# A change to a kernel

A Trainium2 kernel in Tile for eight cores. Each change is traced through the code before it is run; then its result is given, and at the end why.

## The inputs

From the reference program:

~~~python
D_MODEL = 1024
BATCH = 1
SEQ = 2048
DEPTH = 1
N_MIXERS = 3
EPS = 1e-6
CONV_WIDTH = 3
E_CONV = 2 * D_MODEL
HEAD_DIM = 64
ATT_HEADS = D_MODEL // HEAD_DIM
E_ATT = ATT_HEADS * HEAD_DIM
DILATION_PATTERNS = ((128, 1), (512, 4), (2048, 16))
N_DIL_GROUPS = len(DILATION_PATTERNS)
ATT_BLOCK = 128
REL_BUCKETS = 32
REL_MAX_DIST = 2048
NEG_INF = -1e30
E_SSM = D_MODEL
SSM_GROUP = 16
SSM_GROUPS = E_SSM // SSM_GROUP
SSM_STATE = 64
DT_MIN = 0.001
DT_MAX = 0.1
kernel_name = 'hybrid_conv_dilattn_s5_adaln_trunk'
_drawn_inputs = setup_float32
def setup_float32(seed: int = 0) -> dict:
    key = jax.random.key(0)
    ks = iter(jax.random.split(key, 64))
    def nrm(shape, scale):
        return jax.random.normal(next(ks), shape, jnp.float32) * scale
    D = D_MODEL
    inp = {}
    inp['x'] = nrm((BATCH, SEQ, D), 1.0)
    inp['c'] = nrm((BATCH, D), 1.0)
    inp['rel_bias'] = nrm((REL_BUCKETS, N_DIL_GROUPS * ATT_HEADS), 0.1)
    inp['final_g'] = 1.0 + nrm((D,), 0.01)
    def ada(prefix):
        inp[prefix + 'ada_w'] = nrm((D, 3 * D), 0.5 * D ** -0.5)
        inp[prefix + 'ada_b'] = nrm((3 * D,), 0.01)
    def conv_layer(prefix):
        ada(prefix)
        inp[prefix + 'w_in'] = nrm((D, 4 * E_CONV), D ** -0.5)
        inp[prefix + 'conv_w'] = nrm((CONV_WIDTH, E_CONV), CONV_WIDTH ** -0.5)
        inp[prefix + 'conv_b'] = nrm((E_CONV,), 0.01)
        inp[prefix + 'w_out'] = nrm((E_CONV, D), E_CONV ** -0.5)
    conv_layer('l0_')
    ada('l1_')
    inp['l1_w_in'] = nrm((D, (3 * N_DIL_GROUPS + 1) * E_ATT), D ** -0.5)
    inp['l1_w_out'] = nrm((E_ATT, D), E_ATT ** -0.5)
    ada('l2_')
    inp['l2_w_in'] = nrm((D, 2 * E_SSM), D ** -0.5)
    inp['l2_log_dt'] = jax.random.uniform(next(ks), (SSM_GROUPS,), jnp.float32, math.log(DT_MIN), math.log(DT_MAX))
    inp['l2_lambda_re'] = -0.5 + nrm((SSM_GROUPS, SSM_STATE), 0.01)
    inp['l2_lambda_im'] = math.pi * jnp.arange(SSM_STATE, dtype=jnp.float32)[None, :] + nrm((SSM_GROUPS, SSM_STATE), 0.01)
    inp['l2_b_re'] = nrm((SSM_GROUPS, SSM_STATE, SSM_GROUP), (2 * SSM_GROUP) ** -0.5)
    inp['l2_b_im'] = nrm((SSM_GROUPS, SSM_STATE, SSM_GROUP), (2 * SSM_GROUP) ** -0.5)
    inp['l2_c_re'] = nrm((SSM_GROUPS, SSM_GROUP, SSM_STATE), SSM_STATE ** -0.5)
    inp['l2_c_im'] = nrm((SSM_GROUPS, SSM_GROUP, SSM_STATE), SSM_STATE ** -0.5)
    inp['l2_d_skip'] = nrm((E_SSM,), 1.0)
    inp['l2_w_glu'] = nrm((E_SSM, E_SSM), E_SSM ** -0.5)
    inp['l2_b_glu'] = nrm((E_SSM,), 0.01)
    inp['l2_w_out'] = nrm((E_SSM, D), E_SSM ** -0.5)
    conv_layer('l3_')
    return inp
def setup_float32(seed=0):
    import zlib
    import numpy as np
    out = dict(_drawn_inputs(seed))
    spreads = {}
    factors = {'final_g': 35.599, 'l0_ada_b': 5.339, 'l0_conv_b': 26.422}
    for name, (base, spread) in spreads.items():
        noise = np.random.default_rng([zlib.crc32(name.encode()), seed]).standard_normal(out[name].shape)
        drawn = base * np.exp(spread * noise) if base else spread * noise
        out[name] = jnp.asarray(drawn.astype(out[name].dtype))
    for name, factor in factors.items():
        out[name] = (out[name] * factor).astype(out[name].dtype)
    return out
def setup_inputs():
    return {k: jnp.asarray(v).astype(jnp.bfloat16) for k, v in setup_float32(0).items()}
~~~

## The kernel

This version passes the check below.

~~~python
import numpy as np
import concourse.bass as bass
import concourse.tile as tile
from concourse import mybir
from concourse.libnrt import get_dma_mask_from_physical, logical_to_physical_core_id, PhysicalAddress
ACT = mybir.ActivationFunctionType
ALU = mybir.AluOpType
ENG = mybir.EngineType
BF = mybir.dt.bfloat16
F32 = mybir.dt.float32
GROUPS = [list(range(8))]
D, S, E = 1024, 2048, 2048
ROWS = S // 8
HALO = 2
NH = ROWS + HALO
KT = D // 128
ET = E // 128
EPS = 1e-6
CW = 256
NL = CW // 128
NARM = 512
EARLY_W = 2
SUBS = ((0, 64), (64, 64), (128, 32), (160, 32), (192, 32), (224, 32))
HC = 16
def input_shard_spec():
    return {"l0_ada_w": (None, ("core_a", "core_b", "hbm")), "l0_ada_b": (("core_a", "core_b", "hbm"),)}
def kernel(tc, ins, outs):
    nc = tc.nc
    x, c, fg = ins["x"], ins["c"], ins["final_g"]
    ada_w, ada_b = ins["l0_ada_w"], ins["l0_ada_b"]
    w_in, conv_w, conv_b, w_out = ins["l0_w_in"], ins["l0_conv_w"], ins["l0_conv_b"], ins["l0_w_out"]
    xf = x[0]
    outf = outs[0][0]
    mask_d = nc.inline_tensor(np.repeat((np.arange(8) > 0).astype(np.float32)[:, None], 128, axis=1), "mask_c")
    def after(inst, *deps):
        for d in deps:
            tc.add_manual_dep(inst.ins, d.ins.name, mybir.DependencyInfo(mybir.DependencyClass.Sync, mybir.DependencyReason.DATA), reason="queue order")
    with (
        tc.tile_pool(name="const", bufs=1) as cp,
        tc.tile_pool(name="wts", bufs=4) as wp,
        tc.tile_pool(name="work", bufs=2) as kp,
        tc.tile_pool(name="psum", bufs=8, space=bass.MemoryType.PSUM) as pp,
    ):
        def ps():
            return pp.tile([128, 512], F32, name="ps", tag="ps")
        zero = cp.tile([128, 512], BF, name="zero")
        ones = cp.tile([1, 128], BF, name="ones")
        dum = cp.tile([1, 2], F32, name="dum")
        eps_t = cp.tile([128, 1], F32, name="eps_t")
        ident = cp.tile([128, 128], BF, name="ident")
        b16 = cp.tile([16, 2, 8], F32, name="b16")
        c_sb = cp.tile([8, 128], BF, name="c_sb")
        ada_sb = cp.tile([128, KT, 384], BF, name="ada_sb")
        adb_sb = cp.tile([1, 384], BF, name="adb_sb")
        x_sb = cp.tile([128, 2, D], BF, name="x_sb")
        xh_sb = cp.tile([16, 128], BF, name="xh_sb")
        mask = cp.tile([128, 1], F32, name="mask")
        rows_sb = cp.tile([64, 128], BF, name="rows_sb")
        wo = cp.tile([128, ET, D], BF, name="wo")
        g_q = {64: cp.tile([128, 512], BF, name="g_q64"), 32: cp.tile([128, 256], BF, name="g_q32")}
        sc = cp.tile([128, 8], BF, name="sc")
        mine = cp.tile([1, 384], BF, name="mine")
        every = cp.tile([1, 8, 384], BF, name="every")
        ss = cp.tile([128, 2], F32, name="ss")
        sh = cp.tile([16, 1], F32, name="sh")
        sd = cp.tile([128, 2], F32, name="sd")
        shd = cp.tile([16, 1], F32, name="shd")
        rs = cp.tile([128, 2], F32, name="rs")
        rsh = cp.tile([16, 1], F32, name="rsh")
        junk = cp.tile([128, D], BF, name="junk")
        junk2 = cp.tile([128, D], BF, name="junk2")
        xn = cp.tile([128, 2, D], BF, name="xn")
        xhn = cp.tile([16, 128], BF, name="xhn")
        xhT = cp.tile([128, HALO, KT], F32, name="xhT")
        modc = cp.tile([128, 2, KT], F32, name="modc")
        hT = cp.tile([128, KT, HC + ROWS], BF, name="hT")
        t1 = cp.tile([128, HALO, KT], F32, name="t1")
        cv = cp.tile([128, 64], F32, name="cv")
        gate_bc = cp.tile([128, D], BF, name="gate_bc")
        yT = cp.tile([128, ET, ROWS], BF, name="yT")
        gats = [cp.tile([128, 8, D * r // 128], BF, name=f"gat{i}") for i, (_, r) in enumerate(SUBS)]
        mg = {r: cp.tile([128, 128], F32, name=f"mg{r}") for r in (64, 32)}
        with tc.manual_schedule(engines={ENG.PE, ENG.Activation, ENG.DVE, ENG.Pool, ENG.SP}):
            nc.vector.memset(zero[:], 0.0)
            nc.vector.memset(dum[:], 1.0)
            nc.vector.memset(ones[:], 1.0)
            nc.vector.memset(eps_t[:], EPS)
            nc.gpsimd.memset(ident[:], 1.0)
            nc.gpsimd.affine_select(out=ident[:], in_=ident[:], pattern=[[-1, 128]], compare_op=ALU.is_equal, fill=0.0, base=0, channel_multiplier=1)
            nc.gpsimd.memset(b16[:], 1.0)
            nc.gpsimd.affine_select(out=b16[:], in_=b16[:], pattern=[[-8, 2], [0, 8]], compare_op=ALU.is_ge, fill=0.0, base=0, channel_multiplier=1)
            nc.gpsimd.affine_select(out=b16[:], in_=b16[:], pattern=[[8, 2], [0, 8]], compare_op=ALU.is_ge, fill=0.0, base=7, channel_multiplier=-1)
            pid = nc.sync.partition_id()
            nc.scalar.dma_start(out=c_sb[:], in_=c[0].rearrange("(k p) -> k p", p=128))
            adv = ada_w.rearrange("(k p) n -> p k n", p=128)
            for h in range(2):
                nc.scalar.dma_start(out=ada_sb[:, 4 * h:4 * h + 4], in_=adv[:, 4 * h:4 * h + 4])
            nc.scalar.dma_start(out=adb_sb[:], in_=ada_b.rearrange("(o n) -> o n", o=1))
            hrow = nc.sync.snap((pid * ROWS + (S - HALO)) % S)
            nc.sync.dma_start(out=x_sb[:, 0, :], in_=xf[bass.ds(pid * ROWS, 128), :])
            nc.sync.dma_start(out=x_sb[:, 1, :], in_=xf[bass.ds(pid * ROWS + 128, 128), :])
            nc.sync.dma_start(out=xh_sb[:], in_=xf[bass.ds(hrow, HALO), :].rearrange("h (k p) -> (h k) p", p=128))
            nc.sync.dma_start(out=mask[:], in_=mask_d[bass.ds(pid, 1), :].rearrange("o p -> p o"))
            nc.scalar.activation(dum[:, 0:1], dum[:, 0:1], ACT.Silu)
            pw = ps()
            def spin(n):
                for _ in range(n):
                    nc.tensor.matmul(pw[:], lhsT=zero[:, 0:128], rhs=zero[:], start=True, stop=True)
            spin(3)
            wv = w_in.rearrange("(k p) (q e) -> p k q e", p=128, q=4)
            w_tiles = []
            late = []
            def load_chunk(j):
                wt = wp.tile([128, KT, 4, CW], BF, name="wt", tag="wt")
                sl = slice(j * CW, (j + 1) * CW)
                if j == 0:
                    for k in range(KT):
                        i = nc.sync.dma_start(out=wt[:, k], in_=wv[:, k, :, sl])
                        if k >= EARLY_W:
                            late.append(i)
                else:
                    for q in range(4):
                        nc.sync.dma_start(out=wt[:, :, q, :], in_=wv[:, :, q, sl])
                w_tiles.append(wt)
            load_chunk(0)
            nc.sync.dma_start(out=rows_sb[0:48, :], in_=conv_w.rearrange("t (e p) -> (t e) p", p=128))
            nc.sync.dma_start(out=rows_sb[48:64, :], in_=conv_b.rearrange("(e p) -> e p", p=128))
            load_chunk(1)
            load_chunk(2)
            load_chunk(3)
            for r in (64, 32):
                n = D * r // 128
                for q in range(128 // r):
                    nc.sync.dma_start(out=g_q[r][q * r:(q + 1) * r, :], in_=fg[q * n:(q + 1) * n].rearrange("(o n) -> o n", o=1).broadcast_to([r, n]))
            wov = w_out.rearrange("(e p) d -> p e d", p=128)
            def load_wo(h):
                nc.sync.dma_start(out=wo[:, 4 * h:4 * h + 4, :], in_=wov[:, 4 * h:4 * h + 4, :])
            for j in range(4, E // CW):
                if j in (5, 7):
                    load_wo((j - 5) // 2)
                load_chunk(j)
            load_wo(2)
            load_wo(3)
            pc = ps()
            pcb = pc[:].bitcast(BF)
            nc.tensor.transpose(pcb[:, 0:8], c_sb[:], ident[0:8, 0:8])
            nc.scalar.activation(sc[:], pcb[:, 0:8], ACT.Silu)
            nc.scalar.activation(dum[:, 1:2], dum[:, 0:1], ACT.Sqrt)
            spin(3)
            pm = ps()
            for k in range(KT):
                nc.tensor.matmul(pm[0:1, 0:384], lhsT=sc[:, k:k + 1], rhs=ada_sb[:, k], start=(k == 0), stop=False)
                if k == KT // 2 - 1:
                    spin(3)
            nc.tensor.matmul(pm[0:1, 0:384], lhsT=ones[0:1, 0:1], rhs=adb_sb[:], start=False, stop=True)
            psh, ph, pmod = ps(), ps(), ps()
            pts = [ps(), ps()]
            def transpose(t):
                for k in range(KT):
                    c0 = (k % 4) * ROWS + t * 128
                    nc.tensor.transpose(pts[k // 4][:].bitcast(BF)[:, c0:c0 + 128], xn[:, t, k * 128:(k + 1) * 128], ident[:])
            nc.vector.scalar_tensor_tensor(junk[:], x_sb[:, 0, :], 1.0, x_sb[:, 0, :], op0=ALU.mult, op1=ALU.mult, accum_out=ss[:, 0:1])
            nc.scalar.activation(sd[:, 0:1], ss[:, 0:1], ACT.Sqrt, bias=eps_t[:], scale=1.0 / D)
            nc.scalar.activation(junk2[:], x_sb[:, 1, :], ACT.Square, accum_out=ss[:, 1:2])
            nc.scalar.activation(sd[:, 1:2], ss[:, 1:2], ACT.Sqrt, bias=eps_t[:], scale=1.0 / D)
            nc.vector.tensor_copy(mine[:], pm[0:1, 0:384])
            with tc.collective(replica_groups=GROUPS, shared_outs=[every[:]], sems=1) as cc:
                (recv,) = cc.sems
                inc = cc.remote_dma_broadcast_einops(every[:], mine[:], remote_sem=recv, repeat="R p n -> S p R n")
                trig = cc.last_trigger
                cc.wait_inc(recv, inc, acquire=[every[:]])
            for i in late:
                after(i, trig)
            nc.vector.reciprocal(rs[:, 0:1], sd[:, 0:1])
            nc.vector.tensor_scalar(xn[:, 0, :], x_sb[:, 0, :], rs[:, 0:1], None, op0=ALU.mult)
            spin(2)
            transpose(0)
            nc.vector.scalar_tensor_tensor(junk[0:16, 0:128], xh_sb[:], 1.0, xh_sb[:], op0=ALU.mult, op1=ALU.mult, accum_out=sh[:])
            nc.tensor.matmul(psh[0:16, 0:1], lhsT=b16[:].rearrange("p a b -> p (a b)"), rhs=sh[:], start=True, stop=True)
            nc.scalar.activation(shd[:], psh[0:16, 0:1], ACT.Sqrt, bias=eps_t[0:16, :], scale=1.0 / D)
            ev = every[:].rearrange("p r n -> p (r n)")
            for k in range(KT):
                for j in range(2):
                    nc.tensor.matmul(pmod[:, j * KT + k:j * KT + k + 1], lhsT=ev[0:1, j * D + k * 128:j * D + (k + 1) * 128], rhs=ones[0:1, 0:1], start=True, stop=True)
            nc.vector.reciprocal(rs[:, 1:2], sd[:, 1:2])
            nc.vector.tensor_scalar(xn[:, 1, :], x_sb[:, 1, :], rs[:, 1:2], None, op0=ALU.mult)
            transpose(1)
            pmv = pmod[:, 0:16].rearrange("p (j k) -> p j k", j=2)
            shm = cp.tile([128, KT], F32, name="shm")
            nc.vector.tensor_scalar(modc[:, 1], pmv[:, 1], 1.0, None, op0=ALU.add)
            nc.vector.tensor_copy(modc[:, 0], pmv[:, 0])
            nc.vector.reciprocal(rsh[:], shd[:])
            nc.vector.tensor_scalar(xhn[:], xh_sb[:], rsh[:, 0:1], None, op0=ALU.mult)
            phb = ph[:].bitcast(BF)
            nc.tensor.transpose(phb[:, 0:16], xhn[:], ident[0:16, 0:16])
            def bc(ap):
                return ap.unsqueeze(1).broadcast_to([128, HALO, KT])
            for k in range(KT):
                src = pts[k // 4][:].bitcast(BF)[:, (k % 4) * ROWS:(k % 4 + 1) * ROWS]
                if k < 4:
                    nc.vector.tensor_scalar(hT[:, k, HC:], src, modc[:, 1, k:k + 1], modc[:, 0, k:k + 1], op0=ALU.mult, op1=ALU.add)
                else:
                    nc.scalar.activation(hT[:, k, HC:], src, ACT.Identity, bias=modc[:, 0, k:k + 1], scale=modc[:, 1, k:k + 1])
                if k == 0:
                    nc.vector.tensor_scalar(shm[:], modc[:, 0], mask[:, 0:1], None, op0=ALU.mult)
                    nc.vector.tensor_scalar(xhT[:], phb[:, 0:16].rearrange("p (h k) -> p h k", h=HALO), mask[:, 0:1], None, op0=ALU.mult)
                    nc.vector.tensor_tensor(t1[:], xhT[:], bc(modc[:, 1]), op=ALU.mult)
                    nc.vector.tensor_tensor(hT[:, :, HC - HALO:HC].rearrange("p k h -> p h k"), t1[:], bc(shm[:]), op=ALU.add)
            nc.scalar.activation(dum[:, 1:2], dum[:, 0:1], ACT.Silu)
            def finish(e, pu, pgc, pgz):
                gcs = kp.tile([128, NH], F32, name="gcs")
                nc.scalar.copy(gcs[:], pgc[:, 0:NH])
                v = kp.tile([128, NH], F32, name="v")
                nc.vector.tensor_tensor(v[:], pu[:, 0:NH], gcs[:], op=ALU.mult)
                t0 = kp.tile([128, ROWS], F32, name="t0")
                nc.scalar.activation(t0[:], v[:, 0:ROWS], ACT.Identity, bias=cv[:, 48 + e:49 + e], scale=cv[:, e:e + 1])
                t1_ = kp.tile([128, ROWS], F32, name="t1_")
                nc.vector.scalar_tensor_tensor(t1_[:], v[:, 1:1 + ROWS], cv[:, 16 + e:17 + e], t0[:], op0=ALU.mult, op1=ALU.add)
                t2_ = kp.tile([128, ROWS], BF, name="t2_")
                nc.vector.scalar_tensor_tensor(t2_[:], v[:, 2:2 + ROWS], cv[:, 32 + e:33 + e], t1_[:], op0=ALU.mult, op1=ALU.add)
                sz = kp.tile([128, ROWS], F32, name="sz")
                nc.scalar.activation(sz[:], pgz[:, ROWS:2 * ROWS], ACT.Silu)
                gz = kp.tile([128, ROWS], BF, name="gz")
                nc.vector.tensor_tensor(gz[:], pgz[:, 0:ROWS], sz[:], op=ALU.mult)
                nc.vector.tensor_tensor(yT[:, e, :], gz[:], t2_[:], op=ALU.mult)
            def gate_wo(e0, e1):
                for e in range(e0, e1):
                    nc.vector.tensor_tensor(wo[:, e, :], wo[:, e, :], gate_bc[:], op=ALU.mult)
            def mm(dst, wt, k, q, l, start, stop, cols, **kw):
                nc.tensor.matmul(dst, lhsT=wt[:, k, q, l * 128:(l + 1) * 128], rhs=hT[:, k, cols], start=start, stop=stop, **kw)
            gates = {9: (0, 2), 10: (2, 4), 12: (4, 6), 13: (6, 8), 14: (8, 12), 15: (14, 16)}
            full, body = slice(HC - HALO, HC + ROWS), slice(HC, HC + ROWS)
            for j in range(E // CW):
                wt = w_tiles[j]
                if j == 0:
                    banks = [(ps(), ps(), ps()) for _ in range(NL)]
                    for k in range(KT):
                        a, z = k == 0, k == KT - 1
                        for l in range(NL):
                            pu, pgc, pgz = banks[l]
                            mm(pu[:, 0:NH], wt, k, 0, l, a, z, full)
                            mm(pgc[:, 0:NH], wt, k, 1, l, a, z, full)
                            mm(pgz[:, 0:ROWS], wt, k, 2, l, a, z, body)
                            mm(pgz[:, ROWS:], wt, k, 3, l, False, z, body, skip_group_check=True)
                    cvp = ps()
                    cvb = cvp[:].bitcast(BF)
                    nc.tensor.transpose(cvb[:, 0:64], rows_sb[0:64, :], ident[0:64, 0:64])
                    nc.vector.tensor_copy(cv[:], cvb[:, 0:64])
                    for l in range(NL):
                        finish(l, *banks[l])
                else:
                    for l in range(NL):
                        pu, pgc, pgz = ps(), ps(), ps()
                        for q, dst, cols in ((0, pu[:, 0:NH], full), (1, pgc[:, 0:NH], full), (2, pgz[:, 0:ROWS], body), (3, pgz[:, ROWS:], body)):
                            for k in range(KT):
                                mm(dst, wt, k, q, l, k == 0, k == KT - 1, cols)
                        e = j * NL + l
                        if e == 15:
                            gate_wo(12, 14)
                        finish(e, pu, pgc, pgz)
                        if e in gates:
                            gate_wo(*gates[e])
                if j == 2:
                    for r in (64, 32):
                        g = 128 // r
                        first = mg[r][:, 0:r]
                        nc.gpsimd.tensor_copy(first, ident[:, 0:r])
                        for b in range(1, g):
                            nc.gpsimd.tensor_tensor(first, first, ident[:, b * r:(b + 1) * r], op=ALU.add)
                        for b in range(1, g):
                            nc.gpsimd.tensor_copy(mg[r][:, b * r:(b + 1) * r], first)
                if j == 3:
                    for h in range(2):
                        pg = ps()
                        nc.tensor.matmul(pg[:], lhsT=ones[0:1, :], rhs=ev[0:1, 2 * D + h * 512:2 * D + (h + 1) * 512], start=True, stop=True)
                        nc.scalar.copy(gate_bc[:, h * 512:(h + 1) * 512], pg[:])
            nc.scalar.activation(dum[:, 1:2], dum[:, 0:1], ACT.Sqrt)
            def project(i, mid):
                r0, r = SUBS[i]
                t, c0 = r0 // 128, r0 % 128
                g, n = 128 // r, D * r // 128
                po = ps()
                for e in range(-1, ET):
                    if e == 6 and mid is not None:
                        mid()
                    for q in range(g):
                        lhsT = ident[:, c0:c0 + r] if e < 0 else yT[:, e, r0:r0 + r]
                        rhs = x_sb[:, t, q * n:(q + 1) * n] if e < 0 else wo[:, e, q * n:(q + 1) * n]
                        nc.tensor.matmul(po[q * r:(q + 1) * r, 0:n], lhsT=lhsT, rhs=rhs, start=(e < 0), stop=(e == ET - 1))
                s0 = cp.tile([128, 1], F32, name=f"s0_{i}")
                og = cp.tile([128, n], F32, name=f"og_{i}")
                nc.scalar.activation(junk2[:, 0:n], po[:, 0:n], ACT.Square, accum_out=s0[:])
                nc.vector.tensor_tensor(og[:], po[:, 0:n], g_q[r][:], op=ALU.mult)
                def scale():
                    st = cp.tile([128, 1], F32, name=f"st_{i}")
                    rstd = cp.tile([128, 1], F32, name=f"rstd_{i}")
                    pq = ps()
                    nc.tensor.matmul(pq[:, 0:1], lhsT=mg[r][:], rhs=s0[:, 0:1], start=True, stop=True)
                    nc.scalar.activation(st[:], pq[:, 0:1], ACT.Sqrt, bias=eps_t[:], scale=1.0 / D)
                    nc.vector.reciprocal(rstd[:], st[:])
                    nc.vector.tensor_scalar(gats[i][:, 0, :], og[:], rstd[:, 0:1], None, op0=ALU.mult)
                return scale
            mid = None
            for i in range(len(SUBS)):
                mid = project(i, mid)
            mid()
        outv = outf.rearrange("(k s) d -> s k d", s=ROWS)
        slots = [g[:, 1:8, :] for g in gats]
        with tc.collective(replica_groups=GROUPS, shared_outs=slots, sems=len(SUBS)) as cc:
            for arm in tc.SwitchCoreId([ENG.Pool, ENG.SP], n=NARM):
                rank = arm.logical % 8
                phys = [logical_to_physical_core_id(arm.logical - rank + k, arm.node_id_4, trn_type="TRN2") for k in range(8)]
                if rank == 0:
                    inc = sum(bin(get_dma_mask_from_physical(p, phys[0])).count("1") for p in phys[1:])
                    cc.wait_entry_barrier(synchronizes=slots)
                    for i, (r0, r) in enumerate(SUBS):
                        n = D * r // 128
                        cc.wait_inc(cc.sems[i], inc, acquire=[slots[i]])
                        for q in range(128 // r):
                            nc.sync.dma_start(out=outv[r0:r0 + r, :, q * n:(q + 1) * n], in_=gats[i][q * r:(q + 1) * r])
                else:
                    pa = PhysicalAddress.from_phys(phys[0])
                    m = get_dma_mask_from_physical(phys[rank], phys[0])
                    for i in range(len(SUBS)):
                        cc.remote_dma(gats[i][:, rank, :], gats[i][:, 0, :], remote_sem=cc.sems[i], pid=pa.pnc, routing_id=pa.rid, dma_engine_mask=m)
~~~

## The check

Each version is built for the chip and then run in the instruction-level simulator with its race detector on. The run must end, and the outputs must be finite and agree with the reference within bounds. A version can fail by a data race, a semaphore race, a deadlock, NaN or inf, wrong values, a read of memory that it has not written, or a refusal by the build. The simulator fills memory that was never written with NaN and refuses most reads of bytes that still belong to an earlier tile. Tile gives a tile its slot at its first write; tiles of one tag take their slots in the order in which the code first writes them, while other ready work may be reordered; a deadlock over slots is found when the kernel is built.

## Change 1, to the kernel above

~~~diff
--- before.py
+++ after.py
@@ -79,7 +79,7 @@
         gate_bc = cp.tile([128, D], BF, name="gate_bc")
         yT = cp.tile([128, ET, ROWS], BF, name="yT")
         gats = [cp.tile([128, 8, D * r // 128], BF, name=f"gat{i}") for i, (_, r) in enumerate(SUBS)]
-        mg = {r: cp.tile([128, 128], F32, name=f"mg{r}") for r in (64, 32)}
+        mg = {r: cp.tile([128, r], F32, name=f"mg{r}") for r in (64, 32)}
         with tc.manual_schedule(engines={ENG.PE, ENG.Activation, ENG.DVE, ENG.Pool, ENG.SP}):
             nc.vector.memset(zero[:], 0.0)
             nc.vector.memset(dum[:], 1.0)
@@ -97,9 +97,9 @@
                 nc.scalar.dma_start(out=ada_sb[:, 4 * h:4 * h + 4], in_=adv[:, 4 * h:4 * h + 4])
             nc.scalar.dma_start(out=adb_sb[:], in_=ada_b.rearrange("(o n) -> o n", o=1))
             hrow = nc.sync.snap((pid * ROWS + (S - HALO)) % S)
+            nc.sync.dma_start(out=xh_sb[:], in_=xf[bass.ds(hrow, HALO), :].rearrange("h (k p) -> (h k) p", p=128))
             nc.sync.dma_start(out=x_sb[:, 0, :], in_=xf[bass.ds(pid * ROWS, 128), :])
             nc.sync.dma_start(out=x_sb[:, 1, :], in_=xf[bass.ds(pid * ROWS + 128, 128), :])
-            nc.sync.dma_start(out=xh_sb[:], in_=xf[bass.ds(hrow, HALO), :].rearrange("h (k p) -> (h k) p", p=128))
             nc.sync.dma_start(out=mask[:], in_=mask_d[bass.ds(pid, 1), :].rearrange("o p -> p o"))
             nc.scalar.activation(dum[:, 0:1], dum[:, 0:1], ACT.Silu)
             pw = ps()
@@ -147,22 +147,23 @@
             nc.scalar.activation(sc[:], pcb[:, 0:8], ACT.Silu)
             nc.scalar.activation(dum[:, 1:2], dum[:, 0:1], ACT.Sqrt)
             spin(3)
+            psh, ph, pmod = ps(), ps(), ps()
             pm = ps()
             for k in range(KT):
                 nc.tensor.matmul(pm[0:1, 0:384], lhsT=sc[:, k:k + 1], rhs=ada_sb[:, k], start=(k == 0), stop=False)
-                if k == KT // 2 - 1:
-                    spin(3)
             nc.tensor.matmul(pm[0:1, 0:384], lhsT=ones[0:1, 0:1], rhs=adb_sb[:], start=False, stop=True)
-            psh, ph, pmod = ps(), ps(), ps()
             pts = [ps(), ps()]
             def transpose(t):
                 for k in range(KT):
                     c0 = (k % 4) * ROWS + t * 128
                     nc.tensor.transpose(pts[k // 4][:].bitcast(BF)[:, c0:c0 + 128], xn[:, t, k * 128:(k + 1) * 128], ident[:])
-            nc.vector.scalar_tensor_tensor(junk[:], x_sb[:, 0, :], 1.0, x_sb[:, 0, :], op0=ALU.mult, op1=ALU.mult, accum_out=ss[:, 0:1])
+            def sumsq(out_acc, src, scratch):
+                nc.vector.scalar_tensor_tensor(scratch, src, 1.0, src, op0=ALU.mult, op1=ALU.mult, accum_out=out_acc)
+            sb = cp.tile([128, 2], F32, name="sb")
+            sumsq(sh[:], xh_sb[:], junk[0:16, 0:128])
+            nc.scalar.activation(junk2[:], x_sb[:, 0, :], ACT.Square, accum_out=ss[:, 0:1])
             nc.scalar.activation(sd[:, 0:1], ss[:, 0:1], ACT.Sqrt, bias=eps_t[:], scale=1.0 / D)
-            nc.scalar.activation(junk2[:], x_sb[:, 1, :], ACT.Square, accum_out=ss[:, 1:2])
-            nc.scalar.activation(sd[:, 1:2], ss[:, 1:2], ACT.Sqrt, bias=eps_t[:], scale=1.0 / D)
+            nc.scalar.activation(junk2[:, 512:], x_sb[:, 1, 512:], ACT.Square, accum_out=ss[:, 1:2])
             nc.vector.tensor_copy(mine[:], pm[0:1, 0:384])
             with tc.collective(replica_groups=GROUPS, shared_outs=[every[:]], sems=1) as cc:
                 (recv,) = cc.sems
@@ -171,28 +172,32 @@
                 cc.wait_inc(recv, inc, acquire=[every[:]])
             for i in late:
                 after(i, trig)
+            sumsq(sb[:, 0:1], x_sb[:, 1, 0:512], junk[:, 0:512])
+            nc.vector.tensor_scalar(sb[:, 1:2], sb[:, 0:1], 1.0 / D, EPS, op0=ALU.mult, op1=ALU.add)
+            nc.scalar.activation(sd[:, 1:2], ss[:, 1:2], ACT.Sqrt, bias=sb[:, 1:2], scale=1.0 / D)
             nc.vector.reciprocal(rs[:, 0:1], sd[:, 0:1])
             nc.vector.tensor_scalar(xn[:, 0, :], x_sb[:, 0, :], rs[:, 0:1], None, op0=ALU.mult)
-            spin(2)
-            transpose(0)
-            nc.vector.scalar_tensor_tensor(junk[0:16, 0:128], xh_sb[:], 1.0, xh_sb[:], op0=ALU.mult, op1=ALU.mult, accum_out=sh[:])
             nc.tensor.matmul(psh[0:16, 0:1], lhsT=b16[:].rearrange("p a b -> p (a b)"), rhs=sh[:], start=True, stop=True)
             nc.scalar.activation(shd[:], psh[0:16, 0:1], ACT.Sqrt, bias=eps_t[0:16, :], scale=1.0 / D)
+            spin(5)
+            transpose(0)
             ev = every[:].rearrange("p r n -> p (r n)")
             for k in range(KT):
                 for j in range(2):
                     nc.tensor.matmul(pmod[:, j * KT + k:j * KT + k + 1], lhsT=ev[0:1, j * D + k * 128:j * D + (k + 1) * 128], rhs=ones[0:1, 0:1], start=True, stop=True)
             nc.vector.reciprocal(rs[:, 1:2], sd[:, 1:2])
             nc.vector.tensor_scalar(xn[:, 1, :], x_sb[:, 1, :], rs[:, 1:2], None, op0=ALU.mult)
+            nc.vector.reciprocal(rsh[:], shd[:])
+            nc.vector.tensor_scalar(xhn[:], xh_sb[:], rsh[:, 0:1], None, op0=ALU.mult)
             transpose(1)
+            phb = ph[:].bitcast(BF)
+            nc.tensor.transpose(phb[:, 0:16], xhn[:], ident[0:16, 0:16])
             pmv = pmod[:, 0:16].rearrange("p (j k) -> p j k", j=2)
             shm = cp.tile([128, KT], F32, name="shm")
+            nc.scalar.activation(shm[:], pmv[:, 0], ACT.Copy, scale=mask[:, 0:1])
             nc.vector.tensor_scalar(modc[:, 1], pmv[:, 1], 1.0, None, op0=ALU.add)
             nc.vector.tensor_copy(modc[:, 0], pmv[:, 0])
-            nc.vector.reciprocal(rsh[:], shd[:])
-            nc.vector.tensor_scalar(xhn[:], xh_sb[:], rsh[:, 0:1], None, op0=ALU.mult)
-            phb = ph[:].bitcast(BF)
-            nc.tensor.transpose(phb[:, 0:16], xhn[:], ident[0:16, 0:16])
+            nc.vector.tensor_scalar(xhT[:], phb[:, 0:16].rearrange("p (h k) -> p h k", h=HALO), mask[:, 0:1], None, op0=ALU.mult)
             def bc(ap):
                 return ap.unsqueeze(1).broadcast_to([128, HALO, KT])
             for k in range(KT):
@@ -202,8 +207,6 @@
                 else:
                     nc.scalar.activation(hT[:, k, HC:], src, ACT.Identity, bias=modc[:, 0, k:k + 1], scale=modc[:, 1, k:k + 1])
                 if k == 0:
-                    nc.vector.tensor_scalar(shm[:], modc[:, 0], mask[:, 0:1], None, op0=ALU.mult)
-                    nc.vector.tensor_scalar(xhT[:], phb[:, 0:16].rearrange("p (h k) -> p h k", h=HALO), mask[:, 0:1], None, op0=ALU.mult)
                     nc.vector.tensor_tensor(t1[:], xhT[:], bc(modc[:, 1]), op=ALU.mult)
                     nc.vector.tensor_tensor(hT[:, :, HC - HALO:HC].rearrange("p k h -> p h k"), t1[:], bc(shm[:]), op=ALU.add)
             nc.scalar.activation(dum[:, 1:2], dum[:, 0:1], ACT.Silu)
@@ -228,7 +231,7 @@
                     nc.vector.tensor_tensor(wo[:, e, :], wo[:, e, :], gate_bc[:], op=ALU.mult)
             def mm(dst, wt, k, q, l, start, stop, cols, **kw):
                 nc.tensor.matmul(dst, lhsT=wt[:, k, q, l * 128:(l + 1) * 128], rhs=hT[:, k, cols], start=start, stop=stop, **kw)
-            gates = {9: (0, 2), 10: (2, 4), 12: (4, 6), 13: (6, 8), 14: (8, 12), 15: (14, 16)}
+            gates = {7: (0, 1), 8: (1, 3), 9: (3, 5), 10: (5, 7), 11: (7, 9), 12: (9, 11), 13: (11, 13), 14: (13, 16)}
             full, body = slice(HC - HALO, HC + ROWS), slice(HC, HC + ROWS)
             for j in range(E // CW):
                 wt = w_tiles[j]
@@ -255,20 +258,15 @@
                             for k in range(KT):
                                 mm(dst, wt, k, q, l, k == 0, k == KT - 1, cols)
                         e = j * NL + l
-                        if e == 15:
-                            gate_wo(12, 14)
                         finish(e, pu, pgc, pgz)
                         if e in gates:
                             gate_wo(*gates[e])
                 if j == 2:
                     for r in (64, 32):
                         g = 128 // r
-                        first = mg[r][:, 0:r]
-                        nc.gpsimd.tensor_copy(first, ident[:, 0:r])
+                        nc.gpsimd.tensor_copy(mg[r][:], ident[:, 0:r])
                         for b in range(1, g):
-                            nc.gpsimd.tensor_tensor(first, first, ident[:, b * r:(b + 1) * r], op=ALU.add)
-                        for b in range(1, g):
-                            nc.gpsimd.tensor_copy(mg[r][:, b * r:(b + 1) * r], first)
+                            nc.gpsimd.tensor_tensor(mg[r][:], mg[r][:], ident[:, b * r:(b + 1) * r], op=ALU.add)
                 if j == 3:
                     for h in range(2):
                         pg = ps()
@@ -295,7 +293,8 @@
                     st = cp.tile([128, 1], F32, name=f"st_{i}")
                     rstd = cp.tile([128, 1], F32, name=f"rstd_{i}")
                     pq = ps()
-                    nc.tensor.matmul(pq[:, 0:1], lhsT=mg[r][:], rhs=s0[:, 0:1], start=True, stop=True)
+                    for q in range(g):
+                        nc.tensor.matmul(pq[q * r:(q + 1) * r, 0:1], lhsT=mg[r][:], rhs=s0[:, 0:1], start=True, stop=True)
                     nc.scalar.activation(st[:], pq[:, 0:1], ACT.Sqrt, bias=eps_t[:], scale=1.0 / D)
                     nc.vector.reciprocal(rstd[:], st[:])
                     nc.vector.tensor_scalar(gats[i][:, 0, :], og[:], rstd[:, 0:1], None, op0=ALU.mult)
~~~

### Trace

1. Hunks in order.
 - `mg` shrinks to `[128, r]`.
 - The `xh_sb` load moves ahead of the `x_sb` loads on SP.
 - `psh, ph, pmod` are named before `pm`, and the `spin(3)` inside the `pm` group goes.
 - A `sumsq` helper and a tile `sb` appear. The halo sum moves first on DVE, row tile 0's square sum moves to ACT, and row tile 1's is split 512/512 between ACT and DVE.
 - `spin(2)` becomes `spin(5)`, placed after the `psh` matmul.
 - `rsh`, `xhn`, the `ph` transpose and `xhT` move earlier. `shm` becomes an ACT Copy from `pmod`.
 - `gates` is rewritten, and the `if e == 15: gate_wo(12, 14)` special case goes.
 - The Pool replication of `mg` goes. `pq` is filled by `g` matmuls instead of one.

2. `xh_sb` move. It uses `hrow`, snapped on the line above. No other instruction writes `xh_sb`, and `sumsq(sh[:], xh_sb[:], ...)` waits for the DMA through the tile dependency. Nothing is lost.

3. PSUM tag `ps`, 8 slots, by first write.
 - `pw` comes from `spin(3)`, then `pc` from the transpose, then `pm`.
 - Next is `psh`, now before `transpose(0)`, then `pts[0]` and `pts[1]`, then `pmod`, then `ph`. That is eight tiles for eight slots.
 - Does any of them have to wait? No, since the eighth still finds a free slot. The ninth, `pu` of j=0, finds freed slots, that of `pw` among them, whose last access is `spin(5)`, earlier on PE.
 - j=0 takes six and `cvp` a seventh. Their predecessors are all drained by DVE and ACT work that precedes `finish`.
 No cycle over slots appears.

4. Queue order across DVE, ACT and PE.
 - DVE: `sh` sum, `mine` copy (needs `pm`), `sb` sum, `sb[:, 1:2]`, `rs0`, `xn0`, `rs1` (needs `sd[:, 1:2]`), `xn1`, `rsh` (needs `shd`), `xhn`, `modc`.
 - ACT: `sc`, Square 0, `sd0`, Square 1 half, `sd1` (needs `sb[:, 1:2]`), `shd` (needs `psh`), `shm` (needs `pmod`).
 - PE: `pm`, `psh` (needs `sh`), spins, `transpose(0)`, `pmod` (needs `every`), `transpose(1)`, the `ph` transpose (needs `xhn`).
 Could `rsh` on DVE wait on something behind it? `shd` needs only `psh`, which needs `sh`, the first DVE item of this run. Every wait points backward.

5. Statistics of row tile 1. `ss[:, 1:2]` holds the sum over columns 512 to 1023 and `sb[:, 0:1]` the sum over 0 to 511. `sb[:, 1:2]` is the latter times 1/D plus EPS. `sd1 = sqrt(ss/D + sb1)` is therefore the mean square plus EPS, counted once. The DVE read of `sb[:, 0:1]` straight after its write would be stale without a semaphore, as the Trainium skill's Vector engine page warns. Tile tracks that dependency and emits the wait. `junk` and `junk2` are scratch only.

6. `shm` by ACT: `activation(shm[:], pmv[:, 0], ACT.Copy, scale=mask[:, 0:1])`. The source is PSUM fp32 `[128, 8]`, and the scale is an fp32 `[128, 1]` operand in SBUF written by the mask DMA. The value is `pmod * mask`, the same as `modc[:, 0] * mask`. ACT and DVE both read the `pmod` bank here. The Trainium skill's PSUM page says that even read against read collides, but Tile's bank tracking serialises two engines within one tile. Whether the Copy function takes a pointer scale in the builder is not shown by a printed line. Only a small doubt stays.

7. `xhT` now precedes the k loop and reads `ph`, which the transpose just above writes. `hT[:, :, HC - HALO:HC]` still gets `xhT * modc1 + shm`. The values match.

8. `mg` and `pq`.
 - For r=64, g=2: `mg[p, c] = 1` where p mod 64 = c, from `ident[:, 0:64]` plus `ident[:, 64:128]`. The matmuls write `pq[0:64]` and `pq[64:128]`.
 - For r=32, the outputs start at 0, 32, 64 and 96, legal column tile positions.
 - Each `start=True` clears only the quadrants that it writes, so the parts do not disturb each other, and each is a one-matmul group.
 All 128 partitions are written before the Sqrt reads them.

9. `gates`, coverage. (0,1), (1,3), (3,5), (5,7), (7,9), (9,11), (11,13) and (13,16) cover `wo` columns 0 to 15 once each, so dropping the e == 15 case leaves no gap. The latest loads are `load_wo(2)` and `load_wo(3)`, behind chunk 7 on SP. Chunk 7 waits for chunk 3's slot, freed by PE at j=3, while column 8 is first wanted at e=11 (j=5). No cycle there.

10. `gates`, timing against `gate_bc`. Who writes `gate_bc`, and when? Only `nc.scalar.copy(gate_bc[:, h * 512:(h + 1) * 512], pg[:])`, under `if j == 3:`, placed after the `for l in range(NL)` loop. With NL = 2:
 - j=0: e = 0, 1, the separate branch, no gating.
 - j=2: e = 4, 5, not in `gates`.
 - j=3, l=0: e = 6, not in `gates`.
 - j=3, l=1: e = 3*2+1 = 7. `finish(7, ...)` runs, then `if e in gates` is true and `gate_wo(0, 1)` is issued: `tensor_tensor(wo[:, 0, :], wo[:, 0, :], gate_bc[:], op=ALU.mult)`.
 - Only then does the `if j == 3` block compute `pg` and copy it into `gate_bc`.
 In the old table the first key was 9, at j=4, after the write.

11. Could the tracker or scheduler turn the order round? Dependencies follow the order in which the code issues accesses, so the read at e=7 has no earlier writer to depend on. The later ScalarE copy becomes a write after that read and is held behind it. Every schedule thus reads `gate_bc` with nothing in it. The tile's only earlier mention is its `cp.tile` call, which gives it no slot until a first write. The bytes are unwritten, and if read as NaN would pass through `wo[:, 0, :]` into every `project`.

12. Weighing. Steps 2 to 9 close, apart from the small doubt over Copy with a pointer scale. Step 10 is certain on every schedule: column 0 of `wo` is gated one chunk half too early, from a tile that nothing has written. The forecast is that the check meets a read of never-written memory at `gate_wo(0, 1)`, before any NaN can be reported in an output.

Verdict before the run: it reads memory that it has not written, or goes out of bounds (chance of passing: 3 in 100).

### Result

The version read memory that it had not written, or went out of bounds.

~~~text
concourse.bass_interp.WorkerFailure: Worker process crashed during simulation: 1 (exit code 1), 2 (exit code 1), 3 (exit code 1), 4 (exit code 1), 5 (exit code 1), 6 (exit code 1), 7 (exit code 1), 8 (exit code 1)
Worker 1 raised RuntimeError: Attempt to read data for sbuf tensor gate_bc_140 (id: 40) accessed memory that's uninitialized
(The other workers' errors are in this exception's `raised`, and on stderr.)
~~~

## Trying a fix

Step 10 found this fault: the read of `gate_bc_140` (id: 40) that Worker 1 refuses is that of `gate_wo(0, 1)` at e = 7. A repair must issue both ScalarE copies first; moving their block to j == 2 keeps the new `gates` table.

~~~diff
--- before.py
+++ after.py
@@ -268,5 +268,5 @@
                         for b in range(1, g):
                             nc.gpsimd.tensor_tensor(mg[r][:], mg[r][:], ident[:, b * r:(b + 1) * r], op=ALU.add)
-                if j == 3:
+                if j == 2:
                     for h in range(2):
                         pg = ps()
~~~

Both halves of `gate_bc` are now copied after e = 5, ahead of the first gating at e = 7. `every` arrives before j = 0 can start, so `ev` is ready. The two `pg` tiles take slots whose occupants from j = 1 are drained by `finish(3)`, already issued, so no slot cycle arises. The remaining risk is a fault in the late part that the stop hid, such as the `g` matmuls into `pq`; step 8 holds there. Chance of passing: 93 in 100.

The patched version passed the check.

The run confirms that both `gate_bc` copies now precede the first gating; the patched version was not run on a chip. The patch cures the fault and keeps every key of the new table. It gives up the later place of the two `pg` matmuls and copies, now ahead of j = 3's work in the PE and ACT queues. Folding key 7 into `8: (0, 3)` would also mend it.

## Why change 1 failed

The rule comes from the code's issue order: a read depends only on writes issued before it, and a later write is held behind it and cannot supply it. In the passing kernel the first key was 9, at j=4, after the j=3 copies; that protected it.

A chip would be harmed too: `wo[:, 0, :]` would be scaled by whatever bytes lay there, and every `project` reads it (not run).

The trace in hindsight. Steps 10 and 11 decided it. One side remark is false. Step 3 says "Their predecessors are all drained by DVE and ACT work"; `pw`, whose slot is one of those seven, is touched only by PE matmuls, so six of the seven are drained by DVE or ACT. The conclusion on slots stands. The doubt in step 6 over `ACT.Copy` with a `mask[:, 0:1]` scale is settled for build and simulator: the patched version passed and keeps that line.

To carry over. When a schedule table moves a use earlier in an unrolled loop, work out the iteration and the place within its body where the operand is written, and compare that with the first new key.
